# A change to a kernel

A Trainium2 kernel in Tile. Each change is traced through the code before it is run; then its result is given, and at the end why.

## The inputs

From the reference program:

~~~python
D_MODEL = 1024
BATCH = 1
SEQ = 1024
DEPTH = 1
DEC_BATCH = 8
DEC_SEQ = 4
PAST_LEN = 8192
PAGE_SIZE = 128
GLA_HEADS = 4
GLA_DK = D_MODEL // 8
GLA_DV = D_MODEL // 4
GLA_LOWRANK = 16
GLA_TAU = 16.0
GLA_CHUNK = 16
RET_HEADS = 4
RET_DK = D_MODEL // 4
RET_DV = D_MODEL // 2
RET_CHUNK = 128
ROPE_BASE = 10000.0
GK = GLA_HEADS * GLA_DK
GV = GLA_HEADS * GLA_DV
RK = RET_HEADS * RET_DK
RV = RET_HEADS * RET_DV
IN_SIZES = (GK, GK, GV, GV, GLA_LOWRANK, RK, RK, RV, RV, D_MODEL, D_MODEL)
D_IN = 2 * GK + 2 * GV + GLA_LOWRANK + 2 * RK + 2 * RV + 2 * D_MODEL
DEEPNORM_ALPHA = (2.0 * DEPTH) ** 0.25
DEEPNORM_BETA = (8.0 * DEPTH) ** -0.25
LN_EPS = 1e-5
HEAD_NORM_EPS = 1e-5
kernel_name = 'gla_retnet_gated_hybrid_step'
F32 = jnp.float32
_first_inputs = setup_inputs
_narrow_inputs = setup_inputs
~~~

The reference program's inputs, by name, type and shape:

~~~text
x_prompt: float32 [1, 1024, 1024]
x_sample: float32 [8, 4, 1024]
state_gla: float32 [1, 8, 4, 128, 256]
state_ret: float32 [1, 8, 4, 256, 512]
c_prompt: float32 [1, 1024]
c_sample: float32 [8, 1024]
w_ada: float32 [1, 1024, 3072]
b_ada: float32 [1, 3072]
w_in: float32 [1, 1024, 11280]
w_lr2: float32 [1, 16, 512]
b_lr2: float32 [1, 512]
gla_norm_g: float32 [1, 1024]
ret_norm_g: float32 [1, 2048]
w_branch_gla: float32 [1, 1024, 1024]
w_branch_ret: float32 [1, 2048, 1024]
w_out: float32 [1, 1024, 1024]
ln_g: float32 [1, 1024]
ln_b: float32 [1, 1024]
~~~

## The kernel

This version passes the check below. Parts that the changes do not touch are left out, as marked.

~~~python
from contextlib import ExitStack
from types import SimpleNamespace
import numpy as np
import concourse.bass as bass
import concourse.tile as tile
from concourse import mybir
from concourse._compat import with_exitstack
F32 = mybir.dt.float32
F32R = mybir.dt.float32r
U8 = mybir.dt.uint8
AF = mybir.ActivationFunctionType
ALU = mybir.AluOpType
PSUM = bass.MemoryType.PSUM
DRAM = bass.MemoryType.DRAM
P = 128
KB = 8
NS = 32
HEADS = 4
TH = 512
HT = TH + NS // 2
TA = 2 * HT
SUB = HT // 2
NCH = 8
NG = 44
DK_G, DV_G = 128, 256
DK_R, DV_R = 256, 512
EPS = 1e-5
ALPHA = 2.0 ** 0.25
LOG_GAMMA = np.log1p(-np.exp2(-5.0 - np.arange(HEADS))).astype(np.float32)
GAMMA128 = [float(v) for v in np.exp(np.float32(128.0) * LOG_GAMMA)]
GAMMA4 = [float(v) for v in np.exp(np.float32(4.0) * LOG_GAMMA)]
SUBOFF = (0, 32, 96, 192)
# ... lines 33 to 41 stand in the diff
    dp = ctx.enter_context(tc.tile_pool(name="dp", bufs=1, space=DRAM))
    def ctile(name, shape, dt=F32, eng=None):
        t = const.tile(list(shape), dt, name="c_" + name)
        (eng or nc.gpsimd).dma_start(t, a[name])
        return t
    cT = ctile("cT", [P, KB, 9], eng=nc.sync)
    bada = ctile("bada", [P, 2, KB], eng=nc.sync)
    ident = ctile("ident", [P, P])
    CC = SimpleNamespace()
    def load_consts():
        for name, shape in (("scanm", [P, P + NS]), ("gg", [P, 8]), ("blr2", [P, HEADS]), ("rg", [P, 16]),
                            ("rmask_s", [NS, HEADS, NS]), ("repsr", [P, HEADS]), ("repsr_s", [NS, HEADS]),
                            ("rdw", [P, HEADS]), ("rdw_s", [NS, HEADS]), ("bmask_q", [P, 8, NS]),
                            ("bmask_k", [P, 8])):
            setattr(CC, name, ctile(name, shape, eng=nc.sync))
    modT = const.tile([P, KB, 2, 9], F32, name="modT")
    shiftT, scaleT = modT[:, :, 0, :], modT[:, :, 1, :]
    dec = const.tile([P, HEADS, 16], F32, name="dec")
    ksall = const.tile([P, HEADS, NS], F32, name="ksall")
    mhalf = const.tile([P, 1], F32, name="mhalf")
    nc.gpsimd.memset(mhalf, -0.5)
    gate_d = dp.tile([2, P, 1024], F32, name="gate_d")
    qk_d = [dp.tile([P, 4, 2, TH], F32, name=f"qkd{h}") for h in range(HEADS)]
    v_d = [dp.tile([P, 4, 2, TH], F32, name=f"vd{h}") for h in range(HEADS)]
    z_d = [dp.tile([P, 4, 2, TH], F32, name=f"zd{h}") for h in range(HEADS)]
    gv_d = [dp.tile([P, 2, 2, HT], F32, name=f"gvd{h}") for h in range(HEADS)]
    gz_d = [dp.tile([P, 2, 2, HT], F32, name=f"gzd{h}") for h in range(HEADS)]
    gqt_d = [dp.tile([P, 2, HT], F32, name=f"gqt{h}") for h in range(HEADS)]
    gqh_d = [dp.tile([P, 2, TH], F32, name=f"gqh{h}") for h in range(HEADS)]
    gkt_d = [dp.tile([P, 2, HT], F32, name=f"gkt{h}") for h in range(HEADS)]
    gkh_d = [dp.tile([P, 2, 4, 320], F32, name=f"gkh{h}") for h in range(HEADS)]
    rs_d = [dp.tile([P, 12, NS], F32, name=f"rsd{h}") for h in range(HEADS)]
    th_d = [dp.tile([P, 8, 2, HT], F32, name=f"thd{i}") for i in range(2)]
    m0_d = dp.tile([P, 8, TA], F32, name="m0d")
    og_d = dp.tile([P, 8, TA], F32, name="ogd")
    def split(hi, lo, src, eng=None):
        nc.scalar.activation(hi, src, AF.Copy)
        (eng or nc.vector).tensor_tensor(lo, src, hi.bitcast(F32), op=sub)
    def rsqrt(out, x, eps, n, pre=None):
        if pre is None:
            nc.gpsimd.tensor_scalar(out, x, eps, None, op0=add)
        else:
            nc.gpsimd.tensor_scalar(out, x, eps, pre, op0=add, op1=mult)
        nc.gpsimd.tensor_tensor(out, out, mhalf[:n], op=ALU.pow)
    def pool(stack, name, side="left", **kw):
        return stack.enter_context(tc.tile_pool(name=name, bufs=1, side=side, reuse_waits="tile", **kw))
    def project(early):
        with ExitStack() as cx:
            xp = pool(cx, "xp")
            ps = cx.enter_context(tc.tile_pool(name="psb", bufs=1, space=PSUM))
            _project(cx, xp, ps, early)
    def _project(cx, xp, psp, early):
        XH, XL = {}, {}
        def operands(pl, which):
            for i in which:
                XH[i] = pl.tile([P, 4, HT], F32R, name=f"xh{i}")
                XL[i] = pl.tile([P, 4, HT], F32R, name=f"xl{i}")
        operands(xp, (1, 3, 2, 5, 4, 0))
        wp = None
        mem = SimpleNamespace(cx=None, pool=None, bufs=0)
        def open_mem(name, bufs, side="left"):
            mem.cx = ExitStack()
            mem.pool = pool(mem.cx, name, side)
            mem.bufs = bufs
        def st(name, dt=F32):
            return mem.pool.tile([P, 2, HT], dt, tag="st", name=name, bufs=mem.bufs)
        def bank(tag, name):
            return psp.tile([P, 512], F32, tag=tag, name=name, bufs=2)
        G = [SimpleNamespace(raw={}, T={}, w={}, b={}) for _ in range(NG)]
        def load_raw(g, qs):
            for q in qs:
                t = G[g].raw[q] = wp.tile([P, 512], F32, tag="raw", name="raw", bufs=6)
                nc.sync.dma_start(t, a["wx"][g][:, q[0], q[1]])
        def tsum(g, i):
            r, T = G[g].raw, G[g].T
            t = T[i] = wp.tile([P, 512], F32, tag="T", name="T", bufs=2)
            x, y = {1: lambda: (r[0, 1], r[0, 0]), 2: lambda: (r[1, 1], T[1]),
                    3: lambda: (r[1, 1], r[0, 1]), 4: lambda: (r[1, 0], T[2])}[i]()
            nc.gpsimd.tensor_tensor(t, x, y, op=sub)
        def right(g, p):
# ... lines 122 to 124 left out
        ORDER = ("P2", "P1", "P5", "P6", "P3", "P4", "P7")
        LEFT = {"P1": 0, "P2": 1, "P3": 2, "P4": 3, "P5": 4, "P6": 5, "P7": 6}
        def parts(g, i):
            p = ORDER[i]
            wh = wp.tile([P, 4, P], F32R, tag="wh", name="wh", bufs=4)
            wl = wp.tile([P, 4, P], F32R, tag="wl", name="wl", bufs=4)
            split(wh.rearrange("p j c -> p (j c)"), wl.rearrange("p j c -> p (j c)"), right(g, p))
            G[g].w[p] = wh, wl
# ... lines 133 to 140 left out
        def step(g, i):
            p = ORDER[i]
            q = G[g]
            for s in range(2):
# ... lines 145 to 148 left out
                elif p == "P1":
                    q.b["A", s] = bank("A", "psA")
                    prod(g, p, s, q.b["A", s], True, True)
                elif p == "P5":
                    q.b["C", s] = bank("C", "psC")
                    prod(g, p, s, q.b["C", s], True, True)
                elif p == "P6":
                    prod(g, p, s, q.b["A", s], False, True)
                elif p == "P3":
                    prod(g, p, s, q.b["C", s], False, True)
                elif p == "P4":
# ... lines 160 to 163 left out
                outs(g, p, s)
        def outs(g, p, s):
            q = G[g]
            c = slice(s * SUB, (s + 1) * SUB)
            A, B, C, D = (q.b.get((k, s)) for k in "ABCD")
            if p == "P1":
                if s == 0:
                    q.C0 = st("C0")
                nc.scalar.activation(q.C0[:, 0, c], A[:, :SUB], AF.Copy)
                nc.vector.tensor_tensor(q.C0[:, 0, c], B[:, :SUB], q.C0[:, 0, c], op=add)
            elif p == "P5":
                if s == 0:
                    q.C1 = st("C1")
                nc.scalar.activation(q.C1[:, 1, c], C[:, :SUB], AF.Copy)
            elif p == "P6":
                nc.scalar.activation(q.C0[:, 1, c], A[:, :SUB], AF.Copy)
            elif p == "P3":
                nc.vector.tensor_tensor(q.C0[:, 1, c], C[:, :SUB], q.C0[:, 1, c], op=add)
            elif p == "P4":
                nc.scalar.activation(q.C1[:, 0, c], D[:, :SUB], AF.Copy)
            elif p == "P7":
                for n in (1, 0):
                    nc.vector.tensor_tensor(q.C1[:, n, c], A[:, :SUB], q.C1[:, n, c], op=add)
# ... lines 187 to 194 left out
            def f(q, t):
                return [lambda: store2(dst, blk, t, q.C1 if t else q.C0)]
            return f
        def post_z(dst, blk, gcol):
            def f(q, t):
                def one(n):
                    C = q.C1 if t else q.C0
                    th = mem.pool.tile([P, HT], F32, tag="zth", name="zth", bufs=2)
                    nc.scalar.activation(th, C[:, n], AF.Tanh, scale=0.5)
                    nc.scalar.activation(C[:, n], C[:, n], AF.Copy, scale=gcol(n))
                    nc.vector.scalar_tensor_tensor(C[:, n], th, 1.0, C[:, n], op0=add, op1=mult)
                    if n:
                        store2(dst, blk, t, C)
                return [lambda: one(0), lambda: one(1)]
            return f
        def post_m(i, blk):
            def f(q, t):
                def one(n):
                    C = q.C1 if t else q.C0
                    nc.scalar.activation(C[:, n], C[:, n], AF.Tanh, scale=0.5)
                    if n:
                        nc.scalar.dma_start(th_d[i][:, blk:blk + 2, t, :], C)
                return [lambda: one(0), lambda: one(1)]
# ... lines 218 to 223 left out
        def post_rot(dst, blk):
            def f(q, t):
                box = {}
                def C():
                    return q.C1 if t else q.C0
                def a0():
                    box["d"] = st("rd")
                    nc.vector.tensor_tensor(box["d"], C()[:, 0].unsqueeze(1).to_broadcast([P, 2, HT]), rot.t[t],
                                            op=mult)
                def a1():
                    nc.gpsimd.tensor_tensor(C()[:, 0], C()[:, 1], rot.t[t][:, 0], op=mult)
                    nc.vector.tensor_tensor(C()[:, 1], C()[:, 1], rot.t[t][:, 1], op=mult)
                def a2():
                    d = box["d"]
                    nc.vector.tensor_tensor(d[:, 0], d[:, 0], C()[:, 1], op=sub)
                    nc.vector.tensor_tensor(d[:, 1], d[:, 1], C()[:, 0], op=add)
                    store2(dst, blk, t, d)
                return [a0, a1, a2]
            return f
        gt = SimpleNamespace(D={})
        def lr_setup():
            wtmp = st("wtmp").rearrange("p a b -> p (a b)")[:, :KB * 16].rearrange("p (k c) -> p k c", k=KB)
            nc.sync.dma_start(wtmp, a["wlr"])
            gt.w = mem.pool.tile([P, 3, 4, 32], F32R, tag="wlr", name="wlr", bufs=1)
# ... lines 248 to 250 left out
            gt.w2 = mem.pool.tile([96, 512], F32R, tag="w2", name="w2", bufs=1)
# ... lines 252 to 271 left out
        def decay(h):
            box = {}
            def mm(t, s):
# ... lines 275 to 280 left out
                nc.vector.tensor_scalar(box["D"][:, t, c], ps, CC.blr2[:, h:h + 1], 0.0, op0=add, op1=ALU.min)
# ... lines 282 to 286 left out
            def scan(t):
                D = box["D"]
                for c in range(4):
                    Dc = D[:, t, c * P:(c + 1) * P]
                    nc.vector.tensor_tensor_scan(Dc, CC.scanm[:, :P], Dc, 0.0, op0=mult, op1=add)
                Ds = D[:, t, TH:]
                nc.vector.tensor_tensor_scan(Ds, CC.scanm[:, P:P + 16], Ds, 0.0, op0=mult, op1=add)
# ... lines 294 to 323 left out
                                                Du[:, :, 15:16].to_broadcast([P, 16, 32]), op=sub)
                    nc.scalar.activation(F[:, :, :TH], F[:, :, :TH], AF.Exp, scale=1.0 / 16)
                def qh2():
                    F = box["F"]
                    for t in range(2):
                        nc.vector.scalar_tensor_tensor(F[:, t, :TH], C(t)[:, 0, :TH], sc_q, F[:, t, :TH],
                                                       op0=mult, op1=mult)
                    nc.sync.dma_start(gqh_d[h], F[:, :, :TH])
                def kt():
                    F = box["F"] = st("kt")
                    for t in range(2):
                        nc.gpsimd.tensor_tensor(F[:, t, :TH].rearrange("p (c t) -> p c t", c=4),
                                                dch(t)[:, :, 127:128].to_broadcast([P, 4, P]), dch(t), op=sub)
                        Db = D[:, t, TH:].rearrange("p (b t) -> p b t", t=4)
                        nc.gpsimd.tensor_tensor(F[:, t, TH:].rearrange("p (b t) -> p b t", t=4),
                                                Db[:, :, 3:4].to_broadcast([P, 4, 4]), Db, op=sub)
                        ks = ksall[:, h, 16 * t:16 * t + 16]
                        nc.scalar.activation(ks, D[:, t, TH:], AF.Exp, scale=-1.0 / 16)
                    nc.scalar.activation(F, F, AF.Exp, scale=1.0 / 16)
                def kt2():
                    F = box["F"]
                    for t in range(2):
                        nc.vector.tensor_tensor(F[:, t], C(t)[:, 1], F[:, t], op=mult)
                        ks = ksall[:, h, 16 * t:16 * t + 16]
                        nc.gpsimd.tensor_tensor(ks, C(t)[:, 1, TH:], ks, op=mult)
                    nc.sync.dma_start(gkt_d[h], F)
                def kh(i):
                    n = 32 * (i + 1)
                    F = box["F"] = st("kh").rearrange("p a b -> p (a b)")[:, :8 * n].rearrange(
                        "p (t c l) -> p t c l", t=2, c=4)
                    for t in range(2):
                        nc.vector.tensor_tensor(F[:, t], dch(t)[:, :, 32 * i + 15:32 * i + 16].to_broadcast([P, 4, n]),
                                                dch(t)[:, :, :n], op=sub)
                    nc.scalar.activation(F.rearrange("p t c l -> p (t c l)"), F.rearrange("p t c l -> p (t c l)"),
                                         AF.Exp, scale=1.0 / 16)
                def kh2(i):
                    n = 32 * (i + 1)
                    F = box["F"]
                    for t in range(2):
                        k = C(t)[:, 1, :TH].rearrange("p (c t) -> p c t", c=4)[:, :, :n]
                        nc.vector.tensor_tensor(F[:, t], k, F[:, t], op=mult)
                        nc.sync.dma_start(gkh_d[h][:, t, :, SUBOFF[i]:SUBOFF[i] + n], F[:, t])
                L = [eD, qt, qh, qh2, kt, kt2]
                for i in range(4):
                    L += [lambda i=i: kh(i), lambda i=i: kh2(i)]
                return L
            return f
        def gi(kind, h, j=0):
            return {"gv": 0, "gqk": 4, "gz": 8}.get(kind, 0) + h if kind[0] == "g" else \
                {"rq": 12, "rk": 16}[kind] + h if kind in ("rq", "rk") else \
                {"rv": 20, "rz": 28}[kind] + 2 * h + j if kind in ("rv", "rz") else {"mg": 36, "mr": 40}[kind] + h
        def gvp(h):
            return gi("gv", h), [], post_copy((gv_d[h],), 0)
        def gzp(h):
            return gi("gz", h), [], post_z((gz_d[h],), 0, lambda n: CC.gg[:, 2 * h + n:2 * h + n + 1])
        def gqp(h):
            return gi("gqk", h), [], post_gla(h)
        def rqp(h):
            return gi("rq", h), [], post_rot((qk_d[h], (h, 0)), 0)
        def rkp(h):
            return gi("rk", h), [], post_rot((qk_d[h], (h, 0)), 2)
        def rvp(h, j):
            return gi("rv", h, j), [], post_copy((v_d[h], (h, 4)), 2 * j)
        def rzp(h, j):
            return gi("rz", h, j), [], post_z((z_d[h], (h, 8)), 2 * j, lambda n: CC.rg[:, 4 * h + 2 * j + n:4 * h + 2 * j + n + 1])
        def mp(i, b):
            return gi(("mg", "mr")[i], b), [], post_m(i, 2 * b)
        def pre(item, units):
            return item[0], item[1] + units, item[2]
        lrs = [lr_setup] + [lambda t=t, s=s: lr(t, s) for t in range(2) for s in range(2)]
        gates = gate_units(st, lambda: bank("ms", "psgate"))
        plan = [gvp(0), pre(gvp(1), lrs), pre(gzp(0), decay(0)), pre(gqp(0), decay(1)), gvp(2), pre(gqp(1), decay(2)),
                gzp(1), pre(gqp(2), decay(3)), gvp(3), gqp(3), gzp(2), pre(gzp(3), [load_rot])]
        for h in range(HEADS):
            plan += [pre(rqp(h), gates[6 * h:6 * h + 3]), pre(rkp(h), gates[6 * h + 3:6 * h + 6])]
        NP1 = len(plan)
        for h in range(HEADS):
            plan += [rvp(h, 0), rvp(h, 1), rzp(h, 0), rzp(h, 1)]
        plan += [mp(1, b) for b in range(4)] + [mp(0, b) for b in range(4)]
        order = [p[0] for p in plan]
# ... lines 404 to 409 stand in the diff
        sup = mem.pool
        cy = ExitStack()
        more = pool(cy, "more")
        def load_ada(i):
            if i % 5 < 3:
                r = sup.tile([P, 2, 4, 256], F32, tag="ada", name="ada", bufs=3)
            else:
                r = more.tile([P, 2, 4, 256], F32, name=f"ada{i}")
            raws[i] = r
            for kh in range(2):
                nc.sync.dma_start(r[:, kh], a["wada"][2 * seq[i] + kh])
        def load_x(i):
            x = xs[seq[i]] = sup.tile([P, 2, HT], F32, tag="xt", name="xt", bufs=6)
            nc.sync.dma_start(x, a["xT"][:, seq[i]])
        def ada(i):
            ps = aps[i] = bank("ms", "psada")
            for k in range(KB):
                nc.tensor.matmul(ps[:9, :256], cT[:, k, :], raws[i][:, k // 4, k % 4, :], start=k == 0, stop=k == KB - 1)
        def fin(i):
            kb = seq[i]
            ps = aps.pop(i)
            m = sup.tile([9, 256], F32, tag="mod", name="mod", bufs=2)
            nc.scalar.activation(m, ps[:9, :256], AF.Copy)
            pt = ps[:, 256:274].rearrange("p (w c) -> p w c", w=2)
            for w in range(2):
                nc.tensor.matmul(pt[:, w, :], m[:, w * P:(w + 1) * P], ident[:9, :9], start=True, stop=True)
            nc.vector.tensor_tensor(modT[:, kb], pt, bada[:, :, kb:kb + 1].to_broadcast([P, 2, 9]), op=add)
        def hcalc(i):
            kb = seq[i]
            x = xs[kb]
            xv = x[:, :, TH:].rearrange("p h (b t) -> p h b t", t=4)
            for op, m in ((mult, scaleT), (add, shiftT)):
                nc.vector.tensor_tensor(xv, xv, m[:, kb, 1:9].rearrange("p (h b) -> p h b", h=2).unsqueeze(3)
                                        .to_broadcast([P, 2, 4, 4]), op=op)
            nc.scalar.activation(x[:, :, :TH], x[:, :, :TH], AF.Identity, scale=scaleT[:, kb, 0:1],
                                 bias=shiftT[:, kb, 0:1])
        S = {}
        def ssum(t, x, y, op):
            nc.vector.tensor_tensor(t, x, y, op=op)
        def hi(j, i, src):
            nc.scalar.activation(XH[i][:, j, :], src, AF.Copy)
        def lo(j, i, src):
            nc.vector.tensor_tensor(XL[i][:, j, :], src, XH[i][:, j, :].bitcast(F32), op=sub)
        def combos(j, what):
            h0, h1 = xs[j], xs[j + 4]
            if what == 0:
                hi(j, 1, h1[:, 0])
                hi(j, 0, h0[:, 0])
                s = S[j] = sup.tile([P, HT], F32, tag="S", name="S", bufs=2)
                ssum(s, h0[:, 1], h1[:, 1], add)
                lo(j, 1, h1[:, 0])
                hi(j, 4, s)
                lo(j, 0, h0[:, 0])
                lo(j, 4, s)
            elif what == 5:
                ssum(S[j], S[j], h0[:, 0], sub)
                hi(j, 5, S[j])
                lo(j, 5, S[j])
            elif what == 2:
                ssum(S[j], h1[:, 0], S[j], sub)
                hi(j, 2, S[j])
                lo(j, 2, S[j])
            elif what == 3:
                hi(j, 3, h1[:, 1])
                lo(j, 3, h1[:, 1])
            else:
                ssum(h0[:, 1], h0[:, 0], h0[:, 1], sub)
                hi(j, 6, h0[:, 1])
                lo(j, 6, h0[:, 1])
        nc.vector.tensor_scalar(bada[:, 1, :], bada[:, 1, :], 1.0, None, op0=add)
        for i in range(5):
            load_ada(i)
            if i < 4:
                load_x(i)
        q0 = G[0]
        def first(j):
            for p, k in (("P2", "B"), ("P1", "A"), ("P5", "C")):
                for s in range(2):
                    prod(0, p, s, q0.b[k, s], True, True, js=(j,))
        for s in range(2):
# ... lines 490 to 500 stand in the diff
            if i == 4:
                cy.close()
                operands(pool(cx, "xp6"), (6,))
                wp = pool(cx, "wpb")
                load_raw(0, ((1, 0), (0, 0), (0, 1), (1, 1)))
                for k in range(5, 8):
# ... lines 507 to 545 stand in the diff
                    todo.pop(0)()
                mem.cx.close()
                open_mem("st2", 4)
                Q.cx = ExitStack()
                Q.units = gla_units(pool(Q.cx, "gk", "right"), lambda: bank("ms", "aux"))
                Q.first = n
            if i == 0:
                todo += plan[g][1]
                rate = -(-len(todo) // 5)
            if i in (4, 5) and g + 1 < NG:
                tsum(g + 1, i - 3)
            if i < 2:
                tsum(g, 4 - i)
            emit_parts(n + AHEAD)
            if i == 2 and g + 1 < NG:
                load_raw(g + 1, ((1, 0), (1, 1)))
            if i == 0 and g and g + 1 < NG:
                load_raw(g + 1, ((0, 0), (0, 1)))
            if g or i > 2:
                step(g, i)
            for _ in range(rate):
                if todo:
                    todo.pop(0)()
            if i in (4, 6):
                todo += plan[g][2](G[g], i // 6)
            if Q.late:
                if Q.late[0]:
                    Q.late[0].pop(0)()
            elif Q.units:
                want = min(len(Q.units), len(Q.units) * (n + 1 - Q.first) // (len(flat) - Q.first - 13))
                while Q.done < want:
                    Q.units[Q.done]()
                    Q.done += 1
                if Q.done == len(Q.units):
                    Q.cx.close()
                    Q.late = [early(lambda: bank("ms", "aux"))]
        while Q.late[0]:
            Q.late[0].pop(0)()
        while todo:
            todo.pop(0)()
        mem.cx.close()
        a["wx"] = wx
    def gate_units(st, bank):
        Gt = SimpleNamespace(raw={}, w={})
        def begin():
            raw(0)
            t = Gt.cT = st("cstk", F32R).rearrange("p a b -> p (a b)")[:, :KB * 64].rearrange("p (k c) -> p k c", k=KB)
            nc.vector.tensor_scalar(t.rearrange("p k c -> p (k c)"), ident[:, 0:1].to_broadcast([P, KB * 64]),
                                    0.0, None, op0=mult)
            nc.scalar.activation(t[:, :, 0:9], cT, AF.Copy)
            nc.vector.tensor_tensor(t[:, :, 32:41], cT, t[:, :, 0:9].bitcast(F32), op=sub)
            Gt.g = st("gn")[:9].rearrange("p a b -> p (a b)")
            nc.gpsimd.dma_start(Gt.g[:, 512:512 + P + NS], a["sel"])
        def raw(n):
            if n < 8:
                Gt.raw[n] = st("graw").rearrange("p a b -> p (a b)")[:, :1024]
                nc.sync.dma_start(Gt.raw[n].rearrange("p (k c) -> p k c", k=4), a["wgate"][n])
        def parts(n):
            Gt.w[n] = [t.rearrange("p a b -> p (a b)")[:, :1024] for t in (st("gwh", F32R), st("gwl", F32R))]
            split(*Gt.w[n], Gt.raw.pop(n))
            raw(n + 1)
        def col(j, kh):
            if kh == 0:
                Gt.ps = bank()
            wh, wl = Gt.w.pop(2 * j + kh)
            for k in range(4):
                for i, w in enumerate((wh, wl)):
                    nc.tensor.matmul(Gt.ps[:64, :256], Gt.cT[:, 4 * kh + k, :], w[:, k * 256:(k + 1) * 256],
                                     start=kh + k + i == 0, stop=kh + k + i == 5)
            if kh == 1:
                g0, g1 = Gt.g[:, 0:256], Gt.g[:, 256:512]
                nc.gpsimd.dma_start(g0, a["bgate"][:, j * 256:(j + 1) * 256].partition_broadcast(9))
                nc.scalar.activation(g1, Gt.ps[32:41, :256], AF.Copy)
                nc.vector.tensor_tensor(g0, Gt.ps[:9, :256], g0, op=add)
                nc.vector.tensor_tensor(g0, g0, g1, op=add)
        def spread(j):
            pm = bank()
            for i, (c0, n) in enumerate(((0, P), (P, NS))):
                ps = pm[:n, i * 256:(i + 1) * 256]
                nc.tensor.matmul(ps, Gt.g[:, 512 + c0:512 + c0 + n], Gt.g[:, 0:256], start=True, stop=True)
# ... lines 626 to 630 left out
        for j in range(4):
            L += [lambda j=j, k=k, f=f: f(j, k) for k in range(2) for f in (lambda j, k: parts(2 * j + k), col)]
# ... lines 633 to 650 left out
    def gla_units(wk, bank):
# ... lines 652 to 664 left out
        def head(h):
            R = SimpleNamespace(l={}, v={}, z={}, cp={}, on={}, s0={})
# ... lines 667 to 678 left out
            def CP(c):
# ... lines 680 to 689 left out
                AT = AT2[c % 2]
# ... lines 691 to 704 left out
            def C(c):
# ... lines 706 to 715 left out
                else:
                    nc.vector.scalar_tensor_tensor(Sn, R.S, dec[:, h, c:c + 1], st, op0=mult, op1=add)
                R.S = Sn
                R.on[c] = norm(po, P)
# ... lines 720 to 724 left out
            def norm(po, n):
                ssq = sm.tile([P, 2], F32, tag="ssq", name="ssq")
                on = wk.tile([P, DV_G], F32, tag="on", name="on", bufs=2)
                nc.scalar.activation(on[:n], po, AF.Square, accum_out=ssq[:n, 0:1])
                rsqrt(ssq[:n, 1:2], ssq[:n, 0:1], EPS * DV_G, n, 1.0 / 64)
                nc.scalar.activation(on[:n], po, AF.Copy, scale=ssq[:n, 1:2])
                return on
            def gated(on, n, z, dsts):
                ps = bank()
                pv = ps[:, :2 * n].rearrange("p (j t) -> p j t", j=2)
                for j in range(2):
                    nc.tensor.transpose(pv[:, j, :], on[:n, j * P:(j + 1) * P], ident[:n, :n])
# ... lines 737 to 740 left out
            def Gc(c):
                gated(R.on.pop(c), P, R.z.pop(c), ((slice(0, P), tok(c)),))
# ... lines 743 to 787 left out
            def SM(b):
# ... lines 789 to 794 left out
                nc.vector.scalar_tensor_tensor(s0, s0, dec[:, h, 8 + b:9 + b], ps[:, :DV_G], op0=mult, op1=add)
                nc.vector.tensor_tensor(R.po, ps[:64, DV_G:], R.po, op=add)
                nc.sync.dma_start(a["o_sgs"][0, b, h], s0)
            def SF():
                t = wk.tile([NS, DV_G], F32, tag="of", name="ostg", bufs=2)
                nc.scalar.activation(t, R.po[NS:2 * NS], AF.Copy)
                nc.vector.tensor_tensor(t, R.po[:NS], t, op=add)
# ... lines 802 to 813 left out
        for h, R in enumerate(hs):
            N = hs[h + 1] if h + 1 < HEADS else None
            sp = list(R.samp)
            for c in range(NCH):
# ... lines 818 to 820 left out
                elif N:
# ... lines 822 to 835 left out
    AT = SimpleNamespace()
    def ret_head(h):
        R = SimpleNamespace(qk={}, A={}, cp={}, vj={}, v={}, z={}, on={}, sb={}, ar={}, st={})
# ... lines 839 to 887 left out
        def norm(po, n, eps_col):
# ... lines 889 to 895 left out
            on = AT.wb.tile([P, DV_R], F32, tag="on", name="on", bufs=2)
            nc.scalar.activation(on[:n], po, AF.Identity, bias=rs[:n, 1:2], scale=rs[:n, 0:1])
            return on
        def C1(c):
# ... lines 900 to 904 left out
            for d in range(2):
# ... lines 906 to 909 left out
                else:
                    nc.vector.scalar_tensor_tensor(S[:, d, :], S[:, d, :], GAMMA128[h], st, op0=mult, op1=add)
            if c == NCH - 1:
                nc.sync.dma_start(a["o_srp"][0, 0, h].rearrange("(d p) v -> p d v", p=P), S)
        def C2(c):
# ... lines 915 to 927 left out
            R.on[c] = norm(po, P, CC.repsr[:, h:h + 1])
        def gated(on, n, z, dsts):
            ps = AT.aux()
            pv = ps[:, :4 * n].rearrange("p (j t) -> p j t", j=4)
            for j in range(4):
                nc.tensor.transpose(pv[:, j, :], on[:n, j * P:(j + 1) * P], ident[:n, :n])
# ... lines 934 to 938 left out
        def G(c):
            gated(R.on.pop(c), P, R.z.pop(c), ((slice(0, P), tok(c)),))
# ... lines 941 to 983 left out
        def smm(b, d):
# ... lines 985 to 991 left out
            nc.vector.scalar_tensor_tensor(s0[:, d, :], s0[:, d, :], GAMMA4[h], st, op0=mult, op1=add)
            if d == 1:
                nc.gpsimd.dma_start(a["o_srs"][0, b, h].rearrange("(d p) v -> p d v", p=P), s0)
        def SF():
            t = AT.wb.tile([NS, DV_R], F32, tag="of", name="ost", bufs=2)
            nc.scalar.activation(t, R.po[NS:2 * NS], AF.Copy)
            nc.vector.tensor_tensor(t, R.po[:NS], t, op=add)
# ... lines 999 to 1004 left out
    def early(aux):
        AT.aux = aux
        AT.cx = ExitStack()
        AT.wa = pool(AT.cx, "ra", "right")
        AT.qz = AT.wa.tile([P, 8 * (4 * NS + 4)], F32R, name="qz")
        zeros(AT.qz)
        R = AT.first = ret_head(0)
# ... lines 1012 to 1021 left out
    def attend(cx):
        op_ = pool(cx, "op")
        W = SimpleNamespace(cx=ExitStack())
        AT.wc = pool(W.cx, "rc")
        W.p = pool(W.cx, "wp")
        psA = cx.enter_context(tc.tile_pool(name="psA", bufs=3, space=PSUM))
        psC = cx.enter_context(tc.tile_pool(name="psC", bufs=1, space=PSUM))
# ... lines 1029 to 1045 left out
        def branch(us, fin, pool=None, loads=()):
# ... lines 1047 to 1064 left out
            def B(k, iu):
# ... lines 1066 to 1074 left out
                for j in range(4):
                    first, last = iu == 0 and j == 0, iu == len(us) - 1 and j == 3
                    nc.tensor.matmul(ps, wh[:, j, :], oh[:, j, g0:g1], start=first, stop=False)
# ... lines 1078 to 1082 left out
        def stage(R, N, fill):
# ... lines 1084 to 1089 left out
            if R is not AT.first:
                R.S0()
            for c in range(NCH):
                base, per = c * nf // NCH, nf / NCH
                late = c == 0 and R is AT.first
# ... lines 1095 to 1109 left out
                if not last:
                    R.CPa(c + 1)
                    if c % 2 == 0:
# ... lines 1113 to 1115 left out
                        elif N:
# ... lines 1117 to 1122 left out
                    elif N:
# ... lines 1124 to 1159 left out
        with ExitStack() as c2:
            wk = AT.wb = pool(c2, "rb")
            Rs = [AT.first]
# ... lines 1163 to 1166 left out
            def fin_g(ob, g0, g1, ps, T):
                nc.vector.scalar_tensor_tensor(T[0], T[0], 1.0, ps, op0=add, op1=mult)
# ... lines 1169 to 1184 left out
            def fin_r(h):
                def f(ob, g0, g1, ps, T):
                    A = acc[ob // 4][:, ob % 4, g0:g1]
                    if h == 0:
                        nc.scalar.activation(A, ps, AF.Copy)
                    else:
                        nc.vector.tensor_tensor(A, ps, A, op=add)
# ... lines 1192 to 1203 left out
        W.cx.close()
        AT.cx.close()
        W.p = pool(cx, "wp2", "right")
        mp = pool(cx, "mp")
# ... lines 1208 to 1222 left out
        def fin_m(ob, g0, g1, ps, T):
            th, m0 = T
            A = acc[ob // 4][:, ob % 4, g0:g1]
            nc.vector.tensor_tensor(A, ps, A, op=add)
            nc.vector.scalar_tensor_tensor(A, th, 1.0, A, op0=add, op1=mult)
            nc.gpsimd.tensor_tensor(A, A, m0, op=add)
# ... lines 1229 to 1265 left out
        def blk(i, c):
# ... lines 1267 to 1279 left out
            else:
# ... lines 1281 to 1285 left out
                nc.vector.tensor_tensor(t, t, ps[:NS], op=add)
                nc.vector.tensor_tensor(t, t, gts[:n, cs], op=mult)
            nc.vector.scalar_tensor_tensor(y, y, ALPHA, t, op0=mult, op1=add)
            nc.vector.bn_stats(lst[:n, c, i, :], y)
        def ln(c, last):
# ... lines 1291 to 1298 left out
            for i in range(2):
                cs = slice(i * 512, (i + 1) * 512)
                yh = ys[i, c][:n]
                if last or i:
                    nc.vector.scalar_tensor_tensor(yh, yh, mv[:n, 0:1], lnp[:n, 0, cs], op0=sub, op1=mult)
                    nc.vector.scalar_tensor_tensor(yh, yh, rs[:n, 0:1], lnp[:n, 1, cs], op0=mult, op1=add)
                else:
                    nc.scalar.activation(yh, yh, AF.Identity, bias=rs[:n, 1:2], scale=rs[:n, 0:1])
                    nc.gpsimd.tensor_tensor(yh, yh, lnp[:n, 0, cs], op=mult)
                    nc.gpsimd.tensor_tensor(yh, yh, lnp[:n, 1, cs], op=add)
# ... lines 1309 to 1433 left out
~~~

## The check

Each version is built for the chip and then run in the instruction-level simulator with its race detector on. The run must end, and the outputs must be finite and agree with the reference within bounds. A version can fail by a data race, a semaphore race, a deadlock, NaN or inf, wrong values, a read of memory that it has not written, or a refusal by the build. The simulator fills memory that was never written with NaN and refuses most reads of bytes that still belong to an earlier tile. Tile gives a tile its slot at its first write; tiles of one tag take their slots in the order in which the code first writes them, while other ready work may be reordered; a deadlock over slots is found when the kernel is built.

## Change 1, to the kernel above

~~~diff
--- before.py
+++ after.py
@@ -33,9 +33,21 @@
 TG3 = ((0, 352), (352, 704), (704, 1056))
 def tok(c):
     return (c // 4) * HT + (c % 4) * P
+class InOrder:
+    def __init__(self, tc):
+        self.tc, self.on = tc, False
+    def __getattr__(self, name):
+        eng = getattr(self.tc.nc, name)
+        return Kept(self.tc, eng) if self.on and name in ("tensor", "vector", "scalar") else eng
+class Kept:
+    def __init__(self, tc, eng):
+        self.tc, self.eng = tc, eng
+    def __getattr__(self, name):
+        f = getattr(self.eng, name)
+        return lambda *a, **k: self.tc.keep_in_program_order(f(*a, **k))
 @with_exitstack
 def hybrid_step(ctx: ExitStack, tc: tile.TileContext, a: dict):
-    nc = tc.nc
+    nc = InOrder(tc)
     mult, add, sub = ALU.mult, ALU.add, ALU.subtract
     const = ctx.enter_context(tc.tile_pool(name="const", bufs=1))
     sm = ctx.enter_context(tc.tile_pool(name="sm", bufs=2))
@@ -404,6 +416,12 @@
         assert sorted(order) == list(range(NG))
         wx = a["wx"]
         a["wx"] = [wx[i] for i in order]
+        flat = [(g, i) for g in range(NG) for i in range(7)]
+        started = set()
+        def emit_parts(n):
+            if n < len(flat) and flat[n] not in started:
+                started.add(flat[n])
+                parts(*flat[n])
         seq = (0, 4, 1, 5, 2, 6, 3, 7)
         raws, xs, aps = {}, {}, {}
         open_mem("su", 0, "right")
@@ -490,11 +508,14 @@
             q0.b["B", s] = bank("BD", "psB")
             q0.b["A", s] = bank("A", "psA")
             q0.b["C", s] = bank("C", "psC")
-        later = {2: [(0, 0)], 3: [(0, 5), (0, 2)], 4: [(1, 0)], 5: [(0, 3), (0, 6), (1, 5)], 6: [(2, 0)], 7: [(1, 2)],
-                 8: [(3, 0)]}
+        later = {2: ("o", 0), 3: (5, 0, 2, 0), 4: (3, 0, "o", 1), 5: (6, 0, 5, 1, "w", 0), 6: (2, 1, "o", 2),
+                 7: (3, 1, 6, 1, "w", 1, "w", 2), 8: (5, 2, "o", 3, "f", 1, "f", 2, "f", 3, 5, 3, "out", 0, 2, 2, 2, 3, "w", 3, 3, 2, 3, 3, 6, 2, 6, 3)}
+        nc.on = True
         for i in range(9):
             if i < 8:
                 ada(i)
+            if i == 8:
+                first(0)
             if i:
                 fin(i - 1)
                 hcalc(i - 1)
@@ -507,39 +528,33 @@
                     load_ada(k)
                     load_x(k - 1)
                 load_x(7)
-            for j, w in later.get(i, ()):
-                combos(j, w)
-            if i == 5:
                 tsum(0, 1)
-                for k in range(3):
-                    parts(0, k)
                 tsum(0, 2)
             if i == 6:
                 load_consts()
                 load_raw(1, ((0, 0), (0, 1)))
-        for j in range(4):
-            first(j)
-        su = mem.cx
-        mem.pool, mem.bufs = pool(cx, "st0"), 2
-        for j, w in ((2, 5), (3, 5)):
-            combos(j, w)
-        for p in ORDER[:3]:
-            for s in range(2):
-                outs(0, p, s)
-        for j, w in ((2, 2), (3, 2), (1, 3), (2, 3), (3, 3), (1, 6), (2, 6), (3, 6)):
-            combos(j, w)
+            if i == 8:
+                su = mem.cx
+                mem.pool, mem.bufs = pool(cx, "st0"), 2
+            do = later.get(i, ())
+            for w, j in zip(do[::2], do[1::2]):
+                if w == "w":
+                    emit_parts(j)
+                elif w == "f":
+                    first(j)
+                elif w == "out":
+                    for p in ORDER[:3]:
+                        for s in range(2):
+                            outs(0, p, s)
+                else:
+                    combos(j, 0 if w == "o" else w)
+        nc.on = False
         su.close()
         open_mem("st1", 11)
         todo = []
-        flat = [(g, i) for g in range(NG) for i in range(7)]
         AHEAD = 3
-        started = {(0, 0), (0, 1), (0, 2)}
         rate = 0
         Q = SimpleNamespace(units=[], done=0, first=0, late=None)
-        def emit_parts(n):
-            if n < len(flat) and flat[n] not in started:
-                started.add(flat[n])
-                parts(*flat[n])
         for n, (g, i) in enumerate(flat):
             if i == 0 and g == NP1:
                 while todo:
~~~

### Trace

1. The diff, in order.
- New classes `InOrder` and `Kept`. `nc` becomes a wrapper that passes results of tensor, vector and scalar calls to `tc.keep_in_program_order` while `on` is true.
- `flat`, `started` and `emit_parts` move up, ahead of the setup loop.
- `later` becomes flat pairs covering combos, parts ("w"), `first` ("f") and `outs`; `nc.on` is set.
- `first(0)` goes to trip 8, before `fin(7)`.
- `tsum(0, 1)` and `tsum(0, 2)` go to trip 4; parts 0 to 2 go to trips 5 and 7, part 3 to trip 8. These touch tags T, wh, wl, raw.
- Pool "st0" opens inside trip 8; the block after the loop is gone; `on` is cleared before `su.close()`.
- `started` no longer starts with three entries.

2. Wrapper. `__init__` sets `tc` and `on` as real attributes, so `__getattr__` runs only for other names. `nc.sync` and `nc.gpsimd` return the plain engine at all times, so every DMA here and every `tsum` stays outside the ordering. `nc.on = True` writes the instance attribute, and `split`, `prod` and `outs` fetch `nc.scalar`, `nc.vector` or `nc.tensor` at call time, so they see it. The body of `keep_in_program_order` is not printed; only its name gives an order per engine. Nothing printed contradicts that.

3. Pairs. Trip 8 reads: (5,2) (o,3) (f,1) (f,2) (f,3) (5,3) (out,0) (2,2) (2,3) (w,3) (3,2) (3,3) (6,2) (6,3). All tuples have even length. Combos counted over all trips:
- 0: j=0 at 2, 1 at 4, 2 at 6, 3 at 8.
- 5: at 3, 5, 8, 8.
- 2: at 3, 6, 8, 8.
- 3: at 4, 7, 8, 8.
- 6: at 5, 7, 8, 8.
Each has four j, so no slice of XH or XL is left unwritten before `step`. The mapping `0 if w == "o" else w` agrees with the branches.

4. Is an operand used before its source is final? `combos(j, 0)` reads xs[j] and xs[j+4], which sit at positions 2j and 2j+1 of `seq`. For j=1 that needs `hcalc(3)`, done in trip 4 before the pairs; for j=3, `hcalc(7)` in trip 8, likewise. `combos(j, 6)` overwrites `h0[:, 1]`, which combos 0 reads; it follows combos 0 for every j. S goes 0, then 5, then 2: j=1 is trips 4, 5, 6; j=3 is o, 5, 2 inside trip 8. The arithmetic keeps its order.

5. Does S (bufs=2) run short once vector and scalar are in order? S[2] is first written in trip 6 at (o,2) and needs S[0], last read in `combos(0, 2)` in trip 3. S[3] is written in trip 8 and needs S[1], last read in (2,1), the first pair of trip 6. Both releases come earlier in program order, so these waits point backwards.

6. xt has bufs=6 and eight loads. Trip 4 writes loads of positions 4, 5, 6, 7; positions 6 and 7 need two released tiles. Position 0 is xs[0], last touched in `combos(0, 6)`, first pair of trip 5. Position 1 is xs[4], last touched in `combos(0, 3)`, first pair of trip 4. Could the in-order queues need position 6 or 7 before that? Ahead of (6,0) in trip 5 stand `ada(5)`, `fin(4)` and `hcalc(4)`. They need ada tile 5 and x position 4, both written on sync before position 6. `hcalc(6)` comes in trip 7. The ada tag (bufs=3) reuses tiles 0, 1, 2 for 5, 6, 7, read in trips 0 to 2. No cycle through the sync queue.

7. Pool "more" closes in trip 4 after `ada(4)` is written; it held ada tiles 3 and 4. xp6 takes their space, so the first writes of XH[6] and XL[6] wait on `ada(4)`. `ada(4)` needs an "ms" bank freed by the vector add of `fin(2)`, in trip 3. Backwards again. XH[6] exists from trip 4 and is first written in trip 5.

8. T and wh. T1 and T2 fill the two T slots in trip 4, with raw loaded just before, under the names `G[0].raw` that `tsum` reads. `right` is in lines left out. The flat loop emits part 3 at n=0 and T3 only at n=1, part 5 (P4) at n=2 and part 6 (P7) at n=3. Does part 3 (P6) need T4, now made later than it? Operand 5 is `S - h0[:, 0]`, the second Winograd sum, whose partner is T2 by the formulas `r[1,1] - T[1]`; T2 exists since trip 4. T4 at n=0 takes T1's slot, read by T2 and part 2; T3 at n=1 takes T2's, read by part 3 and T4, all written before. wh and wl have bufs=4: parts 0 to 3 fill them. Part 4, at n=1, needs part 0's slot, last read by `first(3)`. `emit_parts(3)` at n=0 finds (0, 3) in `started`, so no part is emitted twice. raw: four plus two loads at trip 6 make six of six.

9. Tensor order in trip 8: `first(0)`, then the two small matmuls of `fin(7)`, then `first(1)`, `first(2)`, `first(3)`. `first(0)` needs parts 0 to 2 (trips 5 and 7) and XH/XL 1, 0, 4 at j=0 (trip 2). It needs nothing from `fin(7)`. `first(3)` needs (o,3), which is written ahead of it. j still ascends, so a start at j=0 stays first. The banks are two each of BD, A, C and ms, eight in total; the groups in B, A and C stay open while `fin(7)` uses start in an ms bank. The Trainium skill's PSUM page puts the clearing of a start at one 2 KiB bank, so no open sum loses its bits.

10. "ms": trip i writes `ada(i)` before `fin(i-1)`, two banks live; `ada(i+1)` waits for the add of `fin(i-1)`, written before it. In-order tensor then does not block itself.

11. `outs` in trip 8 uses `st`, and `mem.pool` is st0 with bufs 2 from the start of that trip's later half, so C0 and C1 fit. It reads A, B and C after `first(3)`. P6 accumulates into A only at n=3, after that copy; the cross-engine waits are Tile's, as the tiles are declared accesses. Pools st0 left and su right were open together earlier too, so space does not grow. `su` is assigned at i == 8, before `su.close()`.

12. Operands: no new operand appears; the moved instructions keep engine and memory. `ctile` in trip 6 passes `nc.sync`, the plain engine.

13. Forecast. The riskiest access is the load of x position 7 waiting on `combos(0, 6)` while three engines are held to written order; pair (6,0) at the head of trip 5, needing only earlier loads, closes it. Every wait found points backwards in program order, and every value keeps its source. The unprinted `keep_in_program_order` leaves some doubt, but the version is expected to pass.

Verdict before the run: it passes the check (chance of passing: 80 in 100).

### Result

The version passed the check. It also gave the right result on a Trainium2 chip.

## Why change 1 passed

A near version read memory that it had not written, or went out of bounds:

~~~text
RuntimeError: Attempt to read data for sbuf tensor xh1_125 (id: 13) accessed memory that's uninitialized
~~~

From that version to this one:

~~~diff
--- before.py
+++ after.py
@@ -510,5 +510,5 @@
             q0.b["C", s] = bank("C", "psC")
         later = {2: ("o", 0), 3: (5, 0, 2, 0), 4: (3, 0, "o", 1), 5: (6, 0, 5, 1, "w", 0), 6: (2, 1, "o", 2),
-                 7: (3, 1, 6, 1, "w", 1, "w", 2), 8: (5, 2, "o", 3, 5, 3, "out", 0, 2, 2, 2, 3, "w", 3, 3, 2, 3, 3, 6, 2, 6, 3)}
+                 7: (3, 1, 6, 1, "w", 1, "w", 2), 8: (5, 2, "o", 3, "f", 1, "f", 2, "f", 3, 5, 3, "out", 0, 2, 2, 2, 3, "w", 3, 3, 2, 3, 3, 6, 2, 6, 3)}
         nc.on = True
         for i in range(9):
@@ -535,6 +535,4 @@
                 load_raw(1, ((0, 0), (0, 1)))
             if i == 8:
-                for j in range(1, 4):
-                    first(j)
                 su = mem.cx
                 mem.pool, mem.bufs = pool(cx, "st0"), 2
@@ -543,4 +541,6 @@
                 if w == "w":
                     emit_parts(j)
+                elif w == "f":
+                    first(j)
                 elif w == "out":
                     for p in ORDER[:3]:
~~~

The pass hangs most visibly on one pair order in trip 8: `"o", 3, "f", 1, "f", 2, "f", 3`. `combos(3, 0)` writes slice 3 of XH and XL for operands 1, 0 and 4; `first(3)` multiplies exactly those, since `LEFT` gives P2, P1 and P5 operands 1, 0 and 4. Because the "o" pair is written first, the tensor engine's reads are traced after the writes and Tile makes them wait.

The near version had the same combos but ran `for j in range(1, 4): first(j)` ahead of the pair loop of trip 8. Slices 1 and 2 existed then, from trips 4 and 6; slice 3 did not, as `"o", 3` came later. Its message names `xh1_125`, memory uninitialized. P2 comes first in `first` and uses operand 1, so the read is likely that of P2 at j=3; the message names the tensor, not the instruction.

The rule comes from the code and from how Tile tracks accesses: a read waits for writes traced before it, so a read written ahead of its write has nothing to wait for. In the kernel before the change, `for j in range(4): first(j)` stood after the whole loop, which held `8: [(3, 0)]`.

The trace in hindsight. The forecast was right. Step 9 decided it: "`first(3)` needs (o,3), which is written ahead of it", the very order the near version lacked. Step 13 named a different riskiest access, the load of x position 7.

Step 13 is false in "Every wait found points backwards in program order": the loads of positions 6 and 7 are written in trip 4, ahead of its pairs, and need the tiles of positions 0 and 1, last used by `combos(0, 6)` in trip 5 and `combos(0, 3)` in trip 4, so both point forward. Step 6's argument, that nothing ahead of those pairs needs position 6 or 7, is what closes it.

Step 8 is false in "The flat loop emits part 3 at n=0": the pair `"w", 3` emits it in trip 8, and the same step says further on that `emit_parts(3)` at n=0 finds (0, 3) in `started`.

Step 2 rested on the unprinted `keep_in_program_order`, and step 8 on the left-out `right`. The pass settles the deadlock doubt for this version.

To carry over. When matmuls are moved into the loop that builds their operands slice by slice, list for each slice the writer's place and the reader's place in the written order, above all for the last slice.
